# A change to a kernel

A Trainium2 kernel in raw Bass. Each change is traced through the code before it is run; then its result is given, and at the end why.

## The inputs

From the reference program:

~~~python
D_MODEL = 1024
BATCH = 1
SEQ = 512
DEPTH = 1
HEAD_DIM = 64
A_HEADS = 4
IDX_HEADS = 8
IDX_DIM = 32
DSA_TOPK_MAX = 256
B_HEADS = 4
B_KV_HEADS = 2
WINDOW = 128
C_HEADS = 4
MOBA_BLOCK = 256
MOBA_TOPK = 3
MOBA_Q_CHUNK = 64
D_HEADS = 4
Q_BLOCK = 128
N_BRANCH = 4
BRANCH_WIDTH = 4 * HEAD_DIM
PEER_HEADS = 8
N_KEYS = 128
N_EXPERTS = N_KEYS * N_KEYS
PEER_QDIM = 128
PEER_TOPK = 16
PEER_CHUNK = 128
LN_EPS = 1e-5
NEG_INF = -1e30
DEEPNORM_ALPHA = (2 * DEPTH) ** 0.25
DEEPNORM_BETA = (8 * DEPTH) ** -0.25
IN_WIDTHS = (
    A_HEADS * HEAD_DIM, HEAD_DIM, HEAD_DIM,
    IDX_HEADS * IDX_DIM, IDX_DIM, IDX_HEADS,
    B_HEADS * HEAD_DIM, B_KV_HEADS * HEAD_DIM, B_KV_HEADS * HEAD_DIM,
    C_HEADS * HEAD_DIM, C_HEADS * HEAD_DIM, C_HEADS * HEAD_DIM,
    D_HEADS * HEAD_DIM, D_HEADS * HEAD_DIM, D_HEADS * HEAD_DIM,
    N_BRANCH * D_MODEL,
)
IN_COLS = sum(IN_WIDTHS)
V_COLUMN_GROUPS = (2, 8, 11, 14)
kernel_name = 'hybrid_dsa_swa_moba_stickbreak_peer'
def setup_inputs(seed: int = 0) -> dict:
    key = jax.random.key(seed)
    ks = jax.random.split(key, 13)
    nrm = lambda k, shape: jax.random.normal(k, shape, jnp.float32)
    x = nrm(ks[0], (BATCH, SEQ, D_MODEL))
    bounds = np.concatenate([[0], np.cumsum(IN_WIDTHS)])
    col_scale = np.ones((IN_COLS,), np.float32)
    for gi in V_COLUMN_GROUPS:
        col_scale[bounds[gi]:bounds[gi + 1]] = DEEPNORM_BETA
    w_in = nrm(ks[1], (DEPTH, D_MODEL, IN_COLS)) * (D_MODEL ** -0.5) * jnp.asarray(col_scale)
    w_branch = nrm(ks[2], (DEPTH, N_BRANCH, BRANCH_WIDTH, D_MODEL)) * (BRANCH_WIDTH ** -0.5 * DEEPNORM_BETA)
    w_out = nrm(ks[3], (DEPTH, D_MODEL, D_MODEL)) * (D_MODEL ** -0.5 * DEEPNORM_BETA)
    attn_sinks = 0.5 * nrm(ks[4], (DEPTH, B_HEADS))
    ln1_g = 1.0 + 0.02 * nrm(ks[5], (DEPTH, D_MODEL))
    ln1_b = 0.02 * nrm(ks[6], (DEPTH, D_MODEL))
    peer_wq = nrm(ks[7], (DEPTH, D_MODEL, PEER_HEADS * PEER_QDIM)) * (D_MODEL ** -0.5)
    peer_subkeys = nrm(ks[8], (DEPTH, PEER_HEADS, 2, N_KEYS, PEER_QDIM // 2)) * ((PEER_QDIM // 2) ** -0.5)
    peer_u = nrm(ks[9], (DEPTH, N_EXPERTS, D_MODEL)) * (D_MODEL ** -0.5 * DEEPNORM_BETA)
    peer_v = nrm(ks[10], (DEPTH, N_EXPERTS, D_MODEL)) * ((PEER_HEADS * PEER_TOPK) ** -0.5 * DEEPNORM_BETA)
    ln2_g = 1.0 + 0.02 * nrm(ks[11], (DEPTH, D_MODEL))
    ln2_b = 0.02 * nrm(ks[12], (DEPTH, D_MODEL))
    return {'x': x, 'w_in': w_in, 'w_branch': w_branch, 'w_out': w_out, 'attn_sinks': attn_sinks,
            'ln1_g': ln1_g, 'ln1_b': ln1_b, 'peer_wq': peer_wq, 'peer_subkeys': peer_subkeys,
            'peer_u': peer_u, 'peer_v': peer_v, 'ln2_g': ln2_g, 'ln2_b': ln2_b}
def setup_inputs(seed=0):
    import zlib
    import numpy as np
    out = dict(_drawn_inputs(seed))
    spreads = {}
    factors = {'attn_sinks': 8.0,
     'ln1_g': 2.697,
     'ln1_b': 2.731,
     'peer_wq': 4.89,
     'peer_subkeys': 4.872,
     'peer_u': 5.183,
     'peer_v': 4.875,
     'ln2_g': 2.827,
     'ln2_b': 2.887}
    for name, (base, spread) in spreads.items():
        noise = np.random.default_rng([zlib.crc32(name.encode()), seed]).standard_normal(out[name].shape)
        drawn = base * np.exp(spread * noise) if base else spread * noise
        out[name] = jnp.asarray(drawn.astype(out[name].dtype))
    for name, factor in factors.items():
        out[name] = (out[name] * factor).astype(out[name].dtype)
    return out
~~~

## The kernel

This version passes the check below. Parts that the changes do not touch are left out, as marked.

~~~python
import concourse.bass as bass
from concourse import mybir
F32 = mybir.dt.float32
F32R = mybir.dt.float32r
U32 = mybir.dt.uint32
ALU = mybir.AluOpType
ACT = mybir.ActivationFunctionType
P = 128
S = 512
NT = S // P
DM = 1024
KC = DM // P
# ... lines 13 to 18 left out
EH, EK = 8, 16
NK = 128
# ... lines 21 to 32 left out
U_WQ = U_OUT + KC
U_EXP = U_WQ + KC
U_VAL = U_EXP + P
U_END = U_VAL + P
RAW = 4
HI_AHEAD = 3
WARM = 16
LO_AHEAD = 2
TOK = 32
# ... lines 42 to 68 stand in the diff
        [("B", h) for h in (0, 2, 1, 3)] + [("A", h) for h in range(NH)]
Y_SLOT = {"A": 0, "B": 2, "C": 4, "D": 6}
SET = {"C": 0, "B": 0, "D": 6, "A": 6}
# ... lines 72 to 105 left out
def peer_block(nc, xT, x_rows, w_units, u_units, v_rows, u_rows, sinks, ln1_g, ln1_b, subk, ln2_g, ln2_b,
               gelu_d, gate_d, out):
    base = 16512
    def at(name, kb, shape, dt=F32):
        return nc.alloc_sbuf_tensor_at(name, shape, dt, offset=base + int(kb * 1024))
    raw = at("raw", 0, [P, RAW, DM])
    w_hi = at("w_hi", 16, [P, RAW, DM], F32R)
    w_lo = at("w_lo", 32, [P, RAW, DM], F32R)
    tok_hi = at("tok_hi", 48, [P, KC, S], F32R)
    tok_lo = at("tok_lo", 64, [P, KC, S], F32R)
    R = 80
# ... lines 117 to 134 left out
    iota = at("iota", R + 124, [P, P])
    small = at("small", R + 124.5, [P, 160])
# ... lines 137 to 170 left out
    c_top = at("c_top", R + 10, [P, EH, EK])
    c_pos = at("c_pos", R + 10.5, [P, EH, EK], U32)
    c_row = at("c_row", R + 11, [P, EH * EK])
    c_col = at("c_col", R + 11.5, [P, EH * EK])
    c_line, c_low, c_eight = (at(f"c_part{i}", R + 4 + 0.5 * i, [P, EH * EK], U32) for i in range(3))
    c_last, c_second, c_other = (at(f"c_part{i}", R + 4 + 0.5 * i, [P, EH * EK]) for i in range(3, 6))
    pick = at("pick", R + 12, [P, 3, P])
    g_T = at("g_T", R + 14.5, [P, P])
    g_sum = at("g_sum", R + 15.5, [P, 2, EH])
    match = at("match", R + 0, [P, 4, 4, P])
    left = at("left", R + 16, [P, 4, 4, P])
# ... lines 182 to 187 stand in the diff
    w_own = at("w_own", R + 123, [P, P])
    u_got = [at(f"u_got{i}", R + kb, [P, DM]) for i, kb in enumerate((36, 40, 116, 44, 48))]
    v_got = [at(f"v_got{i}", R + 84 + 4 * i, [P, DM]) for i in range(V_SLOTS)]
    own = [at(f"own{i}", R + 108 + 4 * i, [P, DM]) for i in range(2)]
    gate_in = [at("gate_in0", R + 0, [P, NB, GATE_GROUP, TOK]), at("gate_in1", 48, [P, NB, GATE_GROUP, TOK])]
    gelu_in = [at(f"gelu_in{i}", R + 56 + 6 * i, [P, GELU_GROUP, DT]) for i in range(2)]
    gh_hi = at("gh_hi", R + 24, [P, 4, DT], F32R)
    gh_lo = at("gh_lo", R + 30, [P, 4, DT], F32R)
    gh = at("gh", R + 52, [P, 2, DT])
    ln2_gt = at("ln2_gt", 72, [P, DM])
    ln2_bt = at("ln2_bt", 76, [P, DM])
    ps = nc.alloc_psum_tensor("ps", [P, 8, S], F32)
    def sem(name):
        return nc.alloc_semaphore(name)
    const_in, kidx_in, xtok_in, ln_in, sk_in, ln2_in, out_done = (sem(n) for n in (
        "const_in", "kidx_in", "xtok_in", "ln_in", "sk_in", "ln2_in", "out_done"))
    x_in = [sem(f"x_in{i}") for i in range(4)]
    raw_in = [sem(f"raw_in{i}") for i in range(RAW)]
    hi_done, lo_done, unit_done, bank_read = (sem(n) for n in ("hi_done", "lo_done", "unit_done", "bank_read"))
    x_hi, x_lo, consts, const_step, dve_step = (sem(n) for n in (
        "x_hi", "x_lo", "consts", "const_step", "dve_step"))
    score_full, relu_done, idx_added = (sem(n) for n in ("score_full", "relu_done", "idx_added"))
    item_scores, item_read, t_full, t_read_act, t_read_dve, vt_full, vt_read = (sem(n) for n in (
        "item_scores", "item_read", "t_full", "t_read_act", "t_read_dve", "vt_full", "vt_read"))
    nbias_set, exp_done, sink_exp, probs_set = (sem(n) for n in ("nbias_set", "exp_done", "sink_exp", "probs_set"))
    masked_set, abs_set, stick_exp, stick_ln, softplus_set, keep_hi_set, keep_lo_set, signs_set, weight_exp = (sem(n) for n in (
        "masked_set", "abs_set", "stick_exp", "stick_ln", "softplus_set", "keep_hi_set", "keep_lo_set", "signs_set", "weight_exp"))
    pv_done, y_set = sem("pv_done"), sem("y_set")
    y_hi_set, y_lo_set, sig_kept, branch_full, prod_set, merge_step, m_hi_set, m_set = (sem(n) for n in (
        "y_hi_set", "y_lo_set", "sig_kept", "branch_full", "prod_set", "merge_step", "m_hi_set", "m_set"))
    mix_full, norm1_set = sem("mix_full"), sem("norm1_set")
    ffn_full, norm2_set, scaled2_set, last_set = (sem(n) for n in ("ffn_full", "norm2_set", "scaled2_set", "last_set"))
    var_set, std_set, h_set, hT_full, hT_hi, hT_lo = (sem(n) for n in (
        "var_set", "std_set", "h_set", "hT_full", "hT_hi", "hT_lo"))
    sk_zero, sk_hi_set, sk_lo_set, q_hi_set, q_lo_set, sub_full, sub_set = (sem(n) for n in (
        "sk_zero", "sk_hi_set", "sk_lo_set", "q_hi_set", "q_lo_set", "sub_full", "sub_set"))
    lo_pool, lo_dve = sem("lo_pool"), sem("lo_dve")
    gelu_out = [sem(f"gelu_out{i}") for i in range(2)]
    route_step, gexp_in, gexp_done, pick_set, pickT_full, pickT_set = (sem(n) for n in (
        "route_step", "gexp_in", "gexp_done", "pick_set", "pickT_full", "pickT_set"))
# ... lines 228 to 233 stand in the diff
    v_in = [sem(f"v_in{i}") for i in range(V_SLOTS)]
    gate_back = [sem(f"gate_back{i}") for i in range(2)]
    gelu_back = [sem(f"gelu_back{i}") for i in range(2)]
    gh_set, gh_hi_set, gh_lo_set, var2_set, std2_set, out_set, shift_set, last_full, last_times_g = (sem(n) for n in (
        "gh_set", "gh_hi_set", "gh_lo_set", "var2_set", "std2_set", "out_set", "shift_set", "last_full", "last_times_g"))
    def wait_lo(engine, n):
# ... lines 240 to 250 stand in the diff
        return (wq_lo if U_WQ <= n < U_WQ + RAW else w_lo)[:, n % RAW, :]
    def pair_slot(p):
        return Y_SLOT[HEADS[2 * p][0]] + p % 2
# ... lines 254 to 259 left out
    with nc.Block() as block:
        @block.sync
        def _(sp):
            def load_unit(n, src):
                if n >= RAW:
                    wait_lo(sp, n - RAW)
                sp.dma_start(raw[:, n % RAW, :], src).then_inc(raw_in[n % RAW], 16)
            load_unit(0, w_units[0])
            for i in range(4):
                sp.dma_start(x_raw[:, 2 * i:2 * i + 2, :], xT[:, 2 * i:2 * i + 2, :]).then_inc(x_in[i], 16)
            for n in range(1, RAW):
                load_unit(n, w_units[n])
            sp.dma_start(sink_t, sinks.to_broadcast([P, NH])).then_inc(const_in, 16)
            for n in range(RAW, U_OUT):
                load_unit(n, w_units[n])
                if n == U_OUT - 6:
                    sp.wait_ge(y_lo_set, 8)
                    sp.dma_start(x_tok[:], x_rows.rearrange("(t p) d -> p t d", p=P)).then_inc(xtok_in, 16)
            for n in range(U_OUT, U_OUT + 4):
                load_unit(n, w_units[n])
            sp.wait_ge(unit_done, U_OUT)
            sp.dma_start(ln_g[:], ln1_g.to_broadcast([P, DM])).then_inc(ln_in, 16)
            sp.dma_start(ln_b[:], ln1_b.to_broadcast([P, DM])).then_inc(ln_in, 16)
            sp.wait_ge(sk_zero, 1)
# ... lines 284 to 288 left out
            def load_gates(g, part):
                if g >= 2:
                    sp.wait_ge(gh_set, GATE_GROUP * (g - 1))
                slot = g % 2
                if g == 0:
                    half = GATE_GROUP // 2
                    first = (P - KEPT, 0)[part]
                    sp.dma_start(gate_in[slot][:, :, half * part:half * part + half, :],
                                 gate_d[:, :, first:first + half, :].rearrange("b p j t -> p b j t"))\
                        .then_inc(gate_back[slot], 16)
                else:
                    first = GATE_GROUP * g - KEPT
                    sp.dma_start(gate_in[slot][:, 3 * part:3 * part + 3, :, :],
                                 gate_d[3 * part:3 * part + 3, :, first:first + GATE_GROUP, :]
                                 .rearrange("b p j t -> p b j t")).then_inc(gate_back[slot], 16)
            def load_gelu(m):
                sp.wait_ge(gh_set, GELU_GROUP * (m - 1))
                for s in range(2):
                    sp.wait_ge(gelu_out[s], 16 * (2 * m - 2))
# ... lines 308 to 319 stand in the diff
            for j in range(P):
                load_unit(U_VAL + j, v_rows[:, (j - KEPT) % P, :])
                if j == 5:
                    sp.wait_ge(unit_done, U_VAL)
                    sp.dma_start(ln2_gt[:], ln2_g.to_broadcast([P, DM])).then_inc(ln2_in, 16)
                    sp.dma_start(ln2_bt[:], ln2_b.to_broadcast([P, DM])).then_inc(ln2_in, 16)
# ... lines 326 to 330 left out
            for t in range(NT):
                if t < NT - 1:
                    sp.wait_ge(out_set, t + 1)
                    sp.dma_start(out[t * P:(t + 1) * P, :], x_tok[:, t, :]).then_inc(out_done, 16)
            for a in range(2):
                cols = slice(S * a, S * a + S)
                sp.wait_ge(last_set, a + 1)
                sp.dma_start(out[(NT - 1) * P:NT * P, cols], x_tok[:, NT - 1, cols]).then_inc(out_done, 16)
            sp.wait_ge(out_done, 16 * (NT + 1))
        @block.gpsimd
        def _(pool):
# ... lines 342 to 346 left out
            def select(t, op, fill, base, pattern, mult):
                link(pool.affine_select(out=t, in_=t, compare_op=op, fill=fill, base=base, pattern=pattern,
                                        channel_multiplier=mult))
            def split_lo(n, in_loop=0):
                pool.wait_ge(hi_done, in_loop + n + 1)
                pool.tensor_tensor(lo_of(n), raw[:, n % RAW, :], hi_of(n).bitcast(F32),
                                   ALU.subtract).then_inc(lo_done, 1)
            def times_g(t, g_tile, norm_sem, done):
                pool.wait_ge(norm_sem, t + 1)
                pool.tensor_tensor(x_tok[:, t, :], x_tok[:, t, :], g_tile[:], ALU.mult).then_inc(done, 1)
# ... lines 357 to 365 left out
            link(pool.iota(dist_w[:], pattern=[[-1, 2 * P]], base=P, channel_multiplier=1, **exact))
# ... lines 367 to 370 left out
            select(hide[:], ALU.is_gt, -BIG, 0, [[1, P]], -1)
            split_lo(3)
# ... lines 373 to 378 stand in the diff
                    pool.wait_ge(sk_hi_set, 1)
                    pool.tensor_tensor(sk_lo[:], sk_raw[:], sk_hi[:].bitcast(F32), ALU.subtract)\
# ... lines 381 to 385 left out
            def expert_lo(k):
                n = U_EXP + k + LO_AHEAD
                pool.wait_ge(hi_done, n + 1)
                pool.tensor_tensor(w_lo[:, n % RAW, :], raw[:, n % RAW, :], w_hi[:, n % RAW, :].bitcast(F32),
                                   ALU.subtract).then_inc(lo_pool, 1)
            def get_u(e):
# ... lines 392 to 398 stand in the diff
            def get_v(e):
                if e >= V_SLOTS:
                    pool.wait_ge(fma_done, e - V_SLOTS + 1)
# ... lines 402 to 422 stand in the diff
            for t in range(NT - 1):
                times_g(t, ln2_gt, norm2_set, scaled2_set)
                pool.wait_ge(scaled2_set, t + 1)
                pool.tensor_tensor(x_tok[:, t, :], x_tok[:, t, :], ln2_bt[:], ALU.add).then_inc(out_set, 1)
        @block.scalar
        def _(act):
            def split_hi(n):
                act.wait_ge(raw_in[n % RAW], 16 * (n // RAW + 1))
                if U_WQ <= n < U_WQ + RAW:
                    act.wait_ge(prod_set, 4 * KC)
                elif U_WQ + RAW <= n < U_EXP:
                    act.wait_ge(unit_done, n - 2 * RAW + 1)
                elif n >= RAW:
                    act.wait_ge(unit_done, n - RAW + 1)
                act.activation(hi_of(n), raw[:, n % RAW, :], ACT.Copy).then_inc(hi_done, 1)
# ... lines 438 to 442 left out
            def v_to_tokens(n):
                act.wait_ge(vt_full, V_ORDER.index(n) + 1)
# ... lines 445 to 591 left out
            for f in range(16):
                act.wait_ge(sub_full, f + 1)
                act.activation(sub[:, f // 4, S * (f % 4):S * (f % 4) + S], ps[:, 2 + f % 4, :], ACT.Copy)\
                    .then_inc(sub_set, 1)
            def gelu_of(j):
                act.wait_ge(unit_done, U_EXP + j + 1)
                kept = j - (P - KEPT)
                if kept >= 0:
                    to = gelu_in[kept // GELU_GROUP][:, kept % GELU_GROUP, :]
                    act.activation(to, ps[:, j % 2, 0:DT], ACT.Gelu).then_inc(bank_read, 1)
                else:
                    if j >= 2:
                        act.wait_ge(gelu_out[j % 2], 16 * (j // 2))
                    act.activation(gelu_t[:, j % 2, :], ps[:, j % 2, 0:DT], ACT.Gelu).then_inc(bank_read, 1)
                    act.wait_ge(bank_read, BANK_EXP + j + 1)
                    act.dma_start(gelu_d[:, j, :], gelu_t[:, j % 2, :]).then_inc(gelu_out[j % 2], 16)
            def expert_unit(j):
                split_hi(U_EXP + j + HI_AHEAD)
                gelu_of(j)
            def scale_match(q):
                s, quad = q % 4, q % 32
                act.wait_ge(match_set, q + 1)
                act.wait_ge(pickT_set, q // 32 + 1)
                for t in range(4):
                    tok = slice(4 * quad + t, 4 * quad + t + 1)
                    ins = act.activation(right[:, s, t, :], match[:, s, t, :], ACT.Copy, scale=g_T[:, tok])
                ins.then_inc(right_act, 1)
# ... lines 619 to 624 stand in the diff
                               ps[:, 2 + q % 3, :].rearrange("p (t j) -> p j t", t=4), ACT.Copy).then_inc(gate_read, 1)
                if quad == 7:
# ... lines 627 to 633 stand in the diff
                act.activation(pick[:, 2, :], pick[:, 2, :], ACT.Exp).then_inc(gexp_done, 1)
            for k in range(FIRST_UNITS):
                expert_unit(k)
                if k == FIRST_UNITS - 4:
# ... lines 638 to 659 stand in the diff
                act.activation(x_tok[:, t, :], x_tok[:, t, :], ACT.Identity, scale=rstd[:, t:t + 1],
                               bias=newton[:, t:t + 1]).then_inc(norm2_set, 1)
            def gh_high(j):
                act.wait_ge(gh_set, j + 1)
                if j >= 4:
                    act.wait_ge(unit_done, U_VAL + j - 3)
                act.activation(gh_hi[:, j % 4, :], gh[:, j % 2, :], ACT.Copy).then_inc(gh_hi_set, 1)
# ... lines 667 to 674 stand in the diff
            act.activation(h_own[:], h_own[:], ACT.Gelu).then_inc(own_gelu, 1)
            for j in range(P):
                if U_VAL + j + HI_AHEAD < U_END:
                    split_hi(U_VAL + j + HI_AHEAD)
# ... lines 679 to 686 left out
        def _(dve):
# ... lines 688 to 692 left out
            for c in range(0, KC, 2):
                dve.wait_ge(x_hi, c // 2 + 1)
                dve.tensor_tensor(tok_lo[:, c:c + 2, :], x_raw[:, c:c + 2, :], tok_hi[:, c:c + 2, :].bitcast(F32),
                                  ALU.subtract).then_inc(x_lo, 1)
# ... lines 697 to 701 left out
            for s in range(3 * IH):
# ... lines 703 to 709 left out
                else:
                    ins = dve.scalar_tensor_tensor(acc, tmp[:, s % 2, :n], w, acc, ALU.mult, ALU.add)
# ... lines 712 to 724 left out
            def scores(s):
# ... lines 726 to 754 left out
                else:
                    first, last = slice(0, i * P), slice(i * P, n)
# ... lines 757 to 763 left out
            def scores_end(s):
                kind, i = kind_of(s), s % 4
                n = keys_of(kind, i)[1]
                if kind != "D":
# ... lines 768 to 772 left out
                    for ab in range(2):
                        dve.tensor_scalar(row[s % 2][:, ab, :n], row[s % 2][:, ab, :n], rinv[:, ab, i:i + 1],
                                          None, ALU.mult).then_inc(probs_set, 1)
                else:
# ... lines 777 to 779 left out
                    dve.scalar_tensor_tensor(softplus[:, :, :n], ps[:, 2:4, :n], 0.0, logs[:, :, :n],
                                             ALU.max, ALU.add).then_inc(softplus_set, 1)
                    dve.wait_ge(softplus_set, s - 8 + 1)
                    dve.scalar_tensor_tensor(logs[:, :, :n], ps[:, 2:4, :n], 0.0, logs[:, :, :n],
                                             ALU.min, ALU.subtract).then_inc(item_read, 1)
# ... lines 785 to 795 left out
            def keep_low(s):
                n = keys_of("D", s % 4)[1]
                dve.wait_ge(keep_hi_set, s - 8 + 1)
                dve.tensor_tensor(keep_lo[s % 2][:, :, :n], row[s % 2][:, :, :n], keep_hi[s % 2][:, :, :n].bitcast(F32),
                                  ALU.subtract).then_inc(keep_lo_set, 1)
# ... lines 801 to 826 left out
            def gated(c, k):
# ... lines 828 to 830 left out
                else:
                    dve.wait_ge(unit_done, N_ATT + MERGE.index(("branch", c)) + 1)
# ... lines 833 to 836 left out
                to = branch_bank(c, n) if n in (0, 3) else prod[n][:]
                dve.tensor_tensor(to, branch_bank(c, n), gates[:, (4 * c + n) % 16, :], ALU.mult).then_inc(prod_set, 1)
            def merged_low(c):
                dve.wait_ge(m_hi_set, c + 1)
                dve.tensor_tensor(m_lo[:, c, :], merged(c), m_hi[:, c, :].bitcast(F32), ALU.subtract).then_inc(m_set, 1)
            for c in range(KC):
# ... lines 843 to 849 left out
                dve.tensor_tensor(branch_bank(c, 3), branch_bank(c, 3), prod[2][:], ALU.add).then_inc(merge_step, 1)
# ... lines 851 to 853 left out
                dve.tensor_tensor(prod[1][:], branch_bank(c, 0), prod[1][:], ALU.add).then_inc(merge_step, 1)
                dve.wait_ge(merge_step, 3 * c + 2)
                dve.tensor_tensor(merged(c), branch_bank(c, 3), prod[1][:], ALU.add).then_inc(merge_step, 1)
# ... lines 857 to 863 left out
            def norm_first(t, meanwhile=lambda: None):
# ... lines 865 to 873 left out
                dve.tensor_scalar(var_eps[:, one], mean_var[:, t, 1:2], EPS, None, ALU.add).then_inc(var_set, 1)
                dve.scalar_tensor_tensor(z, z, mean_var[:, t, 0:1], ln_g[:], ALU.subtract, ALU.mult).then_inc(norm1_set, 1)
# ... lines 876 to 879 left out
                dve.scalar_tensor_tensor(x_tok[:, t, :], z, rstd[:, one], ln_b[:], ALU.mult, ALU.add).then_inc(h_set, 1)
            def norm_last():
# ... lines 882 to 889 left out
                dve.tensor_scalar(var_eps[:, one], mean_var[:, t, 1:2], EPS, None, ALU.add).then_inc(var2_set, 1)
                z = ps[:, 2 * t:2 * t + 2, :].rearrange("p a n -> p (a n)")
                dve.scalar_tensor_tensor(z, z, mean_var[:, t, 0:1], ln2_gt[:], ALU.subtract, ALU.mult).then_inc(last_times_g, 1)
# ... lines 893 to 895 left out
                for a in range(2):
                    cols = slice(S * a, S * a + S)
                    dve.scalar_tensor_tensor(x_tok[:, t, cols], ps[:, 2 * t + a, :], rstd[:, one], ln2_bt[:, cols],
                                             ALU.mult, ALU.add).then_inc(last_set, 1)
            def hT_low(t):
                dve.wait_ge(hT_hi, t + 1)
                dve.tensor_tensor(tok_lo[:, :, t * P:(t + 1) * P],
                                  ps[:, 2 * t:2 * t + 2, :].rearrange("p a (c q) -> p (a c) q", c=4),
                                  tok_hi[:, :, t * P:(t + 1) * P].bitcast(F32), ALU.subtract).then_inc(hT_lo, 1)
# ... lines 905 to 917 left out
            for h in range(EH):
                dve.wait_ge(q_hi_set, h + 1)
                dve.tensor_tensor(q_lo[:, h, :], ps[:, h, :], q_hi[:, h, :].bitcast(F32), ALU.subtract)\
                    .then_inc(q_lo_set, 1)
            n_step = [0]
            def settled(ins):
                n_step[0] += 1
                ins.then_inc(route_step, 1)
                dve.wait_ge(route_step, n_step[0])
            def value_lo(k):
                n = U_VAL + k + LO_AHEAD
# ... lines 929 to 934 stand in the diff
                    out=u_got[e % U_SLOTS][:], in0=u_got[e % U_SLOTS][:], in1=ps[:, 6:8, :].rearrange("p a n -> p (a n)"), scale=1.0, scalar=0.0,
                    op0=ALU.mult, op1=ALU.add, accum_out=h_own[:, e:e + 1]).then_inc(dot_done, 1)
            def fma(e):
                dve.wait_ge(v_in[e % V_SLOTS], 16 * (e // V_SLOTS + 1))
                if e < 2:
                    dve.tensor_scalar(own[e][:], v_got[e % V_SLOTS][:], w_own[:, e:e + 1], None, ALU.mult)\
                        .then_inc(fma_done, 1)
                else:
                    dve.wait_ge(fma_done, e - 1)
                    dve.scalar_tensor_tensor(own[e % 2][:], v_got[e % V_SLOTS][:], w_own[:, e:e + 1], own[e % 2][:],
                                             ALU.mult, ALU.add).then_inc(fma_done, 1)
            def route(b, dots_here=lambda: None):
# ... lines 947 to 951 left out
                settled(ins)
                for h, p in halves:
                    ins = dve.max_index(i_top[:, h, p, 0:8], s_top[:, h, p, 0:8], work[:, h, p, :])
                settled(ins)
                for h, p in halves:
                    ins = dve.match_replace(work[:, h, p, :], s_top[:, h, p, 0:8], work[:, h, p, :], TAKEN)
                settled(ins)
                for h, p in halves:
                    ins = dve.max(s_top[:, h, p, 8:16], work[:, h, p, :])
                settled(ins)
# ... lines 962 to 969 stand in the diff
                dve.tensor_tensor(cand[:, :, 2:9, :], s1[:, :, 1:8].unsqueeze(3).to_broadcast([P, EH, 7, 8]),
                                  s2[:, :, 0:8].unsqueeze(2).to_broadcast([P, EH, 7, 8]), ALU.add)
                settled(dve.tensor_tensor(cand[:, :, 9, :], s1[:, :, 8:16], s2[:, :, 0:1].to_broadcast([P, EH, 8]),
                                          ALU.add))
# ... lines 974 to 977 left out
                settled(ins)
# ... lines 979 to 987 left out
                dve.tensor_tensor(pick[:, 2, :].rearrange("p (h k) -> p h k", h=EH), c_top[:],
                                  c_top[:, :, 0:1].to_broadcast([P, EH, EK]), ALU.subtract).then_inc(gexp_in, 1)
                for h in range(EH):
                    ins = dve.max_index(c_pos[:, h, 8:16], c_top[:, h, 8:16], rows[:, h, :])
                settled(ins)
                pos = c_pos[:].rearrange("p h k -> p (h k)")
                dve.tensor_scalar(c_line[:], pos, 3, None, ALU.logical_shift_right)
                dve.tensor_scalar(c_low[:], pos, 7, None, ALU.bitwise_and)
                settled(dve.tensor_scalar(c_eight[:], pos, 7, 8, ALU.bitwise_and, ALU.bitwise_or))
                dve.scalar_tensor_tensor(c_last[:], c_line[:], 9.0, c_eight[:], ALU.is_equal, ALU.mult)
                dve.scalar_tensor_tensor(c_second[:], c_line[:], 1.0, c_eight[:], ALU.is_equal, ALU.mult)
                settled(dve.scalar_tensor_tensor(c_other[:], c_line[:], 9.0, c_low[:], ALU.is_lt, ALU.mult))
                dve.scalar_tensor_tensor(c_row[:], c_line[:], -1.0, c_last[:], ALU.add, ALU.max)
# ... lines 1001 to 1008 stand in the diff
                                              iota[:, 0:EK].unsqueeze(1).to_broadcast([P, EH * EK, EK]),
                                              ALU.is_equal))
                    by_head = hot.rearrange("p (h k) c -> p h k c", h=EH)
                    settled(dve.tensor_tensor(by_head, by_head,
                                              i_top[:, :, p, :].unsqueeze(2).to_broadcast([P, EH, EK, EK]), ALU.mult))
                    settled(dve.tensor_reduce(pick[:, p, :], hot, mybir.AxisListType.X, ALU.add))
                    dots_here()
# ... lines 1016 to 1033 stand in the diff
                if q >= 4:
                    dve.wait_ge(gate_full, q - 3)
                first, second, gate = (ps[:, 5, a * P + 4 * quad:a * P + 4 * quad + 4].unsqueeze(2).to_broadcast([P, 4, P])
                                       for a in range(3))
                numbers = iota[:].unsqueeze(1).to_broadcast([P, 4, P])
                dve.tensor_tensor(left[:, s, :, :], numbers, first, ALU.is_equal)
                dve.tensor_tensor(match[:, s, :, :], numbers, second, ALU.is_equal).then_inc(match_set, 1)
                if right_by(q)[0] == "dve":
                    dve.wait_ge(match_set, q + 1)
                    dve.tensor_tensor(right[:, s, :, :], match[:, s, :, :], gate, ALU.mult).then_inc(right_dve, 1)
# ... lines 1044 to 1057 left out
            def gh_low(j):
                dve.wait_ge(gh_hi_set, j + 1)
                dve.tensor_tensor(gh_lo[:, j % 4, :], gh[:, j % 2, :], gh_hi[:, j % 4, :].bitcast(F32),
                                  ALU.subtract).then_inc(gh_lo_set, 1)
# ... lines 1062 to 1070 left out
            def settle_tile(t):
# ... lines 1072 to 1076 left out
                dve.tensor_scalar(var_eps[:, one], mean_var[:, t, 1:2], EPS, None, ALU.add).then_inc(var2_set, 1)
# ... lines 1078 to 1081 left out
            dots, fmas = [0], [0]
            def dots_to(n):
                while dots[0] < min(n, P):
                    dot(dots[0])
                    dots[0] += 1
            def fmas_to(n):
                while fmas[0] < min(n, P):
                    if fmas[0] == 0:
                        dve.wait_ge(own_gelu, 1)
                        settled(dve.tensor_tensor(w_own[:], g_own[:], h_own[:], ALU.mult))
                    fma(fmas[0])
                    fmas[0] += 1
            dve.wait_ge(q_lo_set, EH)
            dve.tensor_copy(ps[:, 6:8, :].rearrange("p a n -> p (a n)"), x_tok[:, 0, :]).then_inc(own_x, 1)
# ... lines 1096 to 1109 stand in the diff
                            dve.wait_ge(gelu_out[i], 16 * (P - KEPT) // 2)
                    times_gelu(j - (P - 3))
                dots_to(dots_by(j))
                if j >= P - 2:
                    gh_low(j - (P - 2))
            for j in range(P):
                if j + LO_AHEAD < P:
# ... lines 1117 to 1131 left out
        def _(pe):
# ... lines 1133 to 1136 left out
            def project(n, bank):
# ... lines 1138 to 1140 left out
                to = ps[:, bank, 0:DT] if n >= U_EXP else ps[:, bank, :]
# ... lines 1142 to 1146 left out
            def att_ready(n):
                if n >= 2:
                    pe.wait_ge(bank_read, n - 1)
                if n - 2 in V_UNITS:
                    pe.wait_ge(vt_read, V_ORDER.index(n - 2) + 1)
# ... lines 1152 to 1169 left out
            def scores(s):
# ... lines 1171 to 1179 left out
                k0, n = keys_of(kind, i)
# ... lines 1181 to 1196 left out
            def weights(s):
# ... lines 1198 to 1200 left out
                if kind == "D":
# ... lines 1202 to 1204 left out
                    for kt in range(i + 1):
                        to = ps[:, 4 + kt // 2, 2 * P * (kt % 2):2 * P * (kt % 2) + 2 * P].rearrange("p (b q) -> p b q", b=2)
# ... lines 1207 to 1217 left out
            def outputs(s):
# ... lines 1219 to 1226 left out
                k0, n = keys_of(kind, i)
# ... lines 1228 to 1263 left out
            def first_unit():
                pe.wait_ge(hi_done, 1)
# ... lines 1266 to 1280 left out
            def second_unit():
                att_ready(1)
                pe.wait_ge(hi_done, 2)
# ... lines 1284 to 1431 left out
            for f in range(16):
# ... lines 1433 to 1435 left out
                for a in range(2):
                    h = 2 * (f % 4) + a
                    tile_ = slice(t * P, (t + 1) * P)
                    last = three(ps[:, 2 + f % 4, 2 * NK * a:2 * NK * a + 2 * NK], q_hi[:, h, tile_], q_lo[:, h, tile_],
                                 sk_hi[:, h, :], sk_lo[:, h, :], True, True)
                last.then_inc(sub_full, 1)
            def expert_unit(j):
                if j >= 2:
# ... lines 1444 to 1450 stand in the diff
            def gates_of(q):
                s = q % 4
                by, count = right_by(q)
                pe.wait_ge(right_act if by == "act" else right_dve, count)
                if q >= 3:
                    pe.wait_ge(gate_read, q - 2)
                for t in range(4):
                    last = pe.matmul(ps[:, 2 + q % 3, t * P:(t + 1) * P], left[:, s, t, :], right[:, s, t, :],
                                     start=True, stop=True)
                last.then_inc(gate_full, 1)
            for j in range(1, FIRST_UNITS):
                expert_unit(j)
# ... lines 1463 to 1474 stand in the diff
                n = U_VAL + j
                wait_lo(pe, n)
# ... lines 1477 to 1480 left out
            pe.wait_ge(gate_read, N_QUAD)
# ... lines 1482 to 1511 left out
    for kind, k in UNITS:
        units.append(_unit(next(proj) if kind == "proj" else gate[k]))
    for kind, c in MERGE:
# ... lines 1515 to 1538 left out
    args.append(nc.dram_tensor("gate_d", (NB, P, P, TOK), F32, kind="Internal").ap())
# ... lines 1540 to 1543 left out
~~~

## The check

Each version is built for the chip and then run in the instruction-level simulator with its race detector on. The run must end, and the outputs must be finite and agree with the reference within bounds. A version can fail by a data race, a semaphore race, a deadlock, NaN or inf, wrong values, a read of memory that it has not written, or a refusal by the build. The simulator fills memory that was never written with NaN and refuses most reads of bytes that still belong to an earlier tile. The race detector takes semaphore waits and drains, with what follows from them, as order. Queue order serves between TensorE's matmuls and transposes, except in the row-tile case below; on another engine it does not order a compute instruction's write after an earlier compute instruction's read, whatever the distance. It also counts as data races, when nothing orders them, two engines on one PSUM bank and 32-partition quadrant, reads included; two matmuls from different row tiles of one tiling mode into one bank and quadrant; and two Pool instructions in which different Q7 cores both read or both write the same 16 partitions, the cores being counted from each operand's start partition. A wait on an engine's compute instruction covers its earlier compute instructions. Most reads of SBUF or PSUM bytes last written under another tensor's name are refused, padding included.

## Change 1, to the kernel above

~~~diff
--- before.py
+++ after.py
@@ -42,27 +42,35 @@
 BANK_EXP = N_ATT + 16
 DT = S - P
 NB = DT // TOK
-N_QUAD = DT // 4
-FIRST_UNITS, ROUTE_UNITS, MARK_UNITS = 16, 14, 16
-TAIL = FIRST_UNITS + 3 * (ROUTE_UNITS + MARK_UNITS)
-ROUTE_DOTS, MARK_DOTS = (3, 6, 6), 30
+PUT_TOK = P
+PUT_BODIES = PUT_TOK // TOK
+N_QUAD = (DT - PUT_TOK) // 4
+FIRST_UNITS, ROUTE_UNITS, MARK_UNITS = 16, 14, 26
+MARK_AT = {2: FIRST_UNITS + 2 * ROUTE_UNITS, 3: FIRST_UNITS + 3 * ROUTE_UNITS + MARK_UNITS}
+ROUTE_AT = {1: FIRST_UNITS, 2: FIRST_UNITS + ROUTE_UNITS, 3: MARK_AT[2] + MARK_UNITS}
+TAIL = MARK_AT[3] + MARK_UNITS
+PACE = {"dots": ((FIRST_UNITS + 6, 0), (ROUTE_AT[2], 3), (MARK_AT[2], 7), (ROUTE_AT[3], 45), (MARK_AT[3], 50),
+                 (TAIL, 90), (P - 4, P)),
+        "puts": ((ROUTE_AT[2] + 1, 0), (MARK_AT[2], 13), (ROUTE_AT[3], 59), (MARK_AT[3], 72), (TAIL, 118),
+                 (TAIL + 5, P))}
 U_SLOTS, V_SLOTS = 5, 6
 FMA_START, FMA_END = 2, P - 12
 KEPT = 8
 GATE_GROUP, GELU_GROUP = 16, 4
-def routed_at(j):
-    return FIRST_UNITS + (j - 1) * (ROUTE_UNITS + MARK_UNITS)
-def dots_before(b):
-    return sum(ROUTE_DOTS[:b]) + MARK_DOTS * b
+def by_unit(kind, k):
+    points = PACE[kind]
+    for (k0, n0), (k1, n1) in zip(points, points[1:]):
+        if k < k1:
+            return n0 + max(0, n1 - n0) * max(0, k + 1 - k0) // (k1 - k0)
+    return points[-1][1]
 def dots_by(k):
-    if k < FIRST_UNITS:
-        return 0
-    b, at = divmod(k - FIRST_UNITS, ROUTE_UNITS + MARK_UNITS)
-    if k >= TAIL:
-        return min(P, dots_before(3) + (P - dots_before(3)) * (k - TAIL + 1) // (P - TAIL - 4))
-    if at < ROUTE_UNITS:
-        return dots_before(b) + ROUTE_DOTS[b] * max(0, at - 6) // (ROUTE_UNITS - 7)
-    return dots_before(b) + ROUTE_DOTS[b] + MARK_DOTS * (at - ROUTE_UNITS + 1) // MARK_UNITS
+    return by_unit("dots", k)
+def quads_in(k):
+    return range(32 * k // MARK_UNITS, 32 * (k + 1) // MARK_UNITS)
+def low_on_dve(k):
+    return MARK_AT[2] <= k < ROUTE_AT[3] and k % 3 > 0 or MARK_AT[3] <= k < TAIL and k % 3 > 0 or TAIL <= k < P
+LOW_DVE = [k for k in range(P) if low_on_dve(k)]
+LOW_POOL = [k for k in range(P) if not low_on_dve(k)]
 def right_by(q):
     return ("dve", q // 4 + 1) if q % 4 == 3 else ("act", q + 1 - (q + 1) // 4)
 HEADS = [("C", h) for h in range(NH)] + [("D", h) for h in range(NH)] + \
@@ -182,6 +190,11 @@
     right = at("right", R + 24, [P, 4, 4, P])
     gelu_t = at("gelu_t", R + 32, [P, 2, DT])
     stage = [at(f"stage{i}", R + 84 + 16 * i, [P, P, TOK]) for i in range(2)]
+    zero = at("zero", R + 84, [P, P // 4 * TOK])
+    put_at = at("put_at", R + 123.5, [P, P], U32)
+    g_put = at("g_put", R + 125.25, [P, P])
+    lane, part = (small[:, 130 + i:131 + i].bitcast(U32) for i in range(2))
+    first_at = small[:, 132:133]
     eid = at("eid", R + 121.5, [P, P], U32)
     g_own = at("g_own", R + 122, [P, P])
     h_own = at("h_own", R + 122.5, [P, P])
@@ -228,6 +241,8 @@
     match_set, right_act, right_dve, gate_full, gate_read = (sem(n) for n in (
         "match_set", "right_act", "right_dve", "gate_full", "gate_read"))
     stage_out = [sem(f"stage_out{i}") for i in range(2)]
+    lane_set, zero_set, zeros_out, put_set, put_out = (sem(n) for n in (
+        "lane_set", "zero_set", "zeros_out", "put_set", "put_out"))
     eid_set, dot_done, own_gelu, fma_done, own_x = (sem(n) for n in (
         "eid_set", "dot_done", "own_gelu", "fma_done", "own_x"))
     u_in = [sem(f"u_in{i}") for i in range(U_SLOTS)]
@@ -240,11 +255,13 @@
         if n < U_EXP + LO_AHEAD:
             engine.wait_ge(lo_done, n + 1)
         else:
-            first = U_EXP + LO_AHEAD
-            if n < first + P:
-                engine.wait_ge(lo_pool, n - first + 1)
+            k = n - U_EXP - LO_AHEAD
+            if k >= P:
+                engine.wait_ge(lo_dve, len(LOW_DVE) + k - P + 1)
+            elif low_on_dve(k):
+                engine.wait_ge(lo_dve, LOW_DVE.index(k) + 1)
             else:
-                engine.wait_ge(lo_dve, n - first - P + 1)
+                engine.wait_ge(lo_pool, LOW_POOL.index(k) + 1)
     def hi_of(n):
         return (wq_hi if U_WQ <= n < U_WQ + RAW else w_hi)[:, n % RAW, :]
     def lo_of(n):
@@ -308,12 +325,21 @@
                 first = GELU_GROUP * m - KEPT
                 sp.dma_start(gelu_in[m % 2][:], gelu_d[:, first:first + GELU_GROUP, :])\
                     .then_inc(gelu_back[m % 2], 16)
+            def clear_gates(i):
+                body, line = i // 4, P // 4 * (i % 4)
+                if i == 0:
+                    sp.wait_ge(zero_set, 1)
+                sp.dma_start(gate_d[body, :, line:line + P // 4, :].rearrange("p j t -> p (j t)"), zero[:])\
+                    .then_inc(zeros_out, 16)
             for j in range(P):
                 load_unit(U_EXP + j, u_units[j])
+                if 8 <= j < 8 + 4 * PUT_BODIES:
+                    clear_gates(j - 8)
                 if j == P - 8:
                     sp.wait_ge(gate_read, N_QUAD)
                     for s in range(2):
-                        sp.wait_ge(stage_out[s], 16 * (NB // 2))
+                        sp.wait_ge(stage_out[s], 16 * (NB - PUT_BODIES) // 2)
+                    sp.wait_ge(put_out, 16 * P)
                     load_gates(0, 0)
                 if j == P - 4:
                     load_gates(0, 1)
@@ -373,6 +399,7 @@
             link(pool.memset(neg_after[:], -1.0))
             select(neg_after[:], ALU.is_gt, 0.0, 0, [[-1, P]], 1)
             link(pool.memset(neg_ones[:], -1.0))
+            pool.iota(lane, pattern=[[0, 1]], base=0, channel_multiplier=1).then_inc(lane_set, 1)
             pool.iota(iota[:], pattern=[[1, P]], base=0, channel_multiplier=0, **exact).then_inc(consts, 1)
             for n in range(4, U_EXP + LO_AHEAD):
                 if n == U_WQ + RAW:
@@ -392,7 +419,7 @@
                 if e >= U_SLOTS:
                     pool.wait_ge(dot_done, e - U_SLOTS + 1)
                 elif e == 3:
-                    pool.wait_ge(pick_set, 2)
+                    pool.wait_ge(put_set, 1)
                 pool.indirect_dma_start(
                     out=u_got[e % U_SLOTS][:], out_offset=None, in_=u_rows,
                     in_offset=bass.IndirectOffsetOnAxis(ap=eid[:, e:e + 1], axis=0)).then_inc(u_in[e % U_SLOTS], 16)
@@ -402,21 +429,40 @@
                 pool.indirect_dma_start(
                     out=v_got[e % V_SLOTS][:], out_offset=None, in_=v_rows.rearrange("p a d -> (p a) d"),
                     in_offset=bass.IndirectOffsetOnAxis(ap=eid[:, e:e + 1], axis=0)).then_inc(v_in[e % V_SLOTS], 16)
-            got = [0]
+            def put_gate(e):
+                if e == 0:
+                    pool.wait_ge(zeros_out, 16 * 4 * PUT_BODIES)
+                    pool.wait_ge(put_set, 1)
+                elif e % EK == 0:
+                    pool.wait_ge(put_out, 16 * e)
+                pool.indirect_dma_start(
+                    out=gate_d.rearrange("b p j (t o) -> (b p j t) o", o=1),
+                    out_offset=bass.IndirectOffsetOnAxis(ap=put_at[:, e:e + 1], axis=0),
+                    in_=g_put[:, e:e + 1], in_offset=None, compute_op=ALU.add).then_inc(put_out, 16)
+            got, put = [0], [0]
+            def puts_to(n):
+                while put[0] < min(n, P):
+                    put_gate(put[0])
+                    put[0] += 1
             def rows_to(n):
                 while got[0] < min(n, P):
                     get_u(got[0])
                     got[0] += 1
             for k in range(FIRST_UNITS):
+                if k == 4:
+                    pool.wait_ge(sub_full, 16)
+                    pool.memset(zero[:], 0.0).then_inc(zero_set, 1)
                 expert_lo(k)
             pool.wait_ge(eid_set, 1)
             rows_to(3)
             for k in range(FIRST_UNITS, P):
-                expert_lo(k)
+                if not low_on_dve(k):
+                    expert_lo(k)
                 rows_to(dots_by(k - 1) + U_SLOTS if k >= FIRST_UNITS + ROUTE_UNITS else 3)
+                puts_to(by_unit("puts", k))
             rows_to(P)
             for s in range(2):
-                pool.wait_ge(stage_out[s], 16 * (NB // 2))
+                pool.wait_ge(stage_out[s], 16 * (NB - PUT_BODIES) // 2)
             for e in range(P):
                 get_v(e)
             pool.wait_ge(ln2_in, 32)
@@ -619,6 +665,8 @@
             def take_gates(q):
                 body, quad = q // 8, q % 8
                 act.wait_ge(gate_full, q + 1)
+                if q == 0:
+                    act.wait_ge(zeros_out, 16 * 4 * PUT_BODIES)
                 if quad == 0 and body >= 2:
                     act.wait_ge(stage_out[body % 2], 16 * (body // 2))
                 act.activation(stage[body % 2][:, :, 4 * quad:4 * quad + 4],
@@ -627,7 +675,7 @@
                     store_gates(body)
             def store_gates(body):
                 act.wait_ge(gate_read, 8 * body + 8)
-                act.dma_start(gate_d[body].rearrange("p j t -> p (j t)"),
+                act.dma_start(gate_d[PUT_BODIES + body].rearrange("p j t -> p (j t)"),
                               stage[body % 2][:].rearrange("p j t -> p (j t)")).then_inc(stage_out[body % 2], 16)
             def gate_exp(b):
                 act.wait_ge(gexp_in, b + 1)
@@ -638,22 +686,20 @@
                     gate_exp(0)
             for b in range(1, NT):
                 for k in range(ROUTE_UNITS):
-                    expert_unit(routed_at(b) + k)
-                    if k == 0 and b > 1:
-                        take_gates(32 * (b - 1) - 2)
-                        take_gates(32 * (b - 1) - 1)
+                    expert_unit(ROUTE_AT[b] + k)
+                    if k == 0 and b == 3:
+                        for quad in quads_in(MARK_UNITS - 1):
+                            take_gates(quad)
                     if k == ROUTE_UNITS - 3:
                         gate_exp(b)
-                for k in range(MARK_UNITS):
-                    j, q = routed_at(b) + ROUTE_UNITS + k, 32 * (b - 1) + 2 * k
-                    if k > 0:
-                        take_gates(q - 2)
-                        take_gates(q - 1)
-                    split_hi(U_EXP + j + HI_AHEAD)
-                    for quad in (q, q + 1):
-                        if right_by(quad)[0] == "act":
-                            scale_match(quad)
-                    gelu_of(j)
+                for k in range(MARK_UNITS if b > 1 else 0):
+                    for quad in quads_in(k - 1) if k > 0 else ():
+                        take_gates(32 * (b - 2) + quad)
+                    split_hi(U_EXP + MARK_AT[b] + k + HI_AHEAD)
+                    for quad in quads_in(k):
+                        if right_by(32 * (b - 2) + quad)[0] == "act":
+                            scale_match(32 * (b - 2) + quad)
+                    gelu_of(MARK_AT[b] + k)
             def finish_norm(t):
                 root(t, var2_set, std2_set)
                 act.wait_ge(shift_set, t + 1)
@@ -667,8 +713,8 @@
             for j in range(TAIL, P):
                 expert_unit(j)
                 if j == TAIL:
-                    take_gates(N_QUAD - 2)
-                    take_gates(N_QUAD - 1)
+                    for quad in quads_in(MARK_UNITS - 1):
+                        take_gates(32 + quad)
                 if j >= P - 3:
                     gh_high(j - (P - 3))
             act.wait_ge(dot_done, P)
@@ -929,6 +975,11 @@
                 dve.wait_ge(hi_done, n + 1)
                 dve.tensor_tensor(w_lo[:, n % RAW, :], raw[:, n % RAW, :], w_hi[:, n % RAW, :].bitcast(F32),
                                   ALU.subtract).then_inc(lo_dve, 1)
+            def unit_lo(k):
+                n = U_EXP + k + LO_AHEAD
+                dve.wait_ge(hi_done, n + 1)
+                dve.tensor_tensor(w_lo[:, n % RAW, :], raw[:, n % RAW, :], w_hi[:, n % RAW, :].bitcast(F32),
+                                  ALU.subtract).then_inc(lo_dve, 1)
             def dot(e):
                 dve.wait_ge(u_in[e % U_SLOTS], 16 * (e // U_SLOTS + 1))
                 dve.tensor_tensor_reduce(
@@ -962,8 +1013,8 @@
                 for h, p in halves:
                     ins = dve.max_index(i_top[:, h, p, 8:16], s_top[:, h, p, 8:16], work[:, h, p, :])
                 settled(ins)
-                if b > 1:
-                    dve.wait_ge(gate_full, 32 * (b - 1))
+                if b == 3:
+                    dve.wait_ge(gate_full, 32)
                 s1, s2 = s_top[:, :, 0, :], s_top[:, :, 1, :]
                 dve.tensor_tensor(cand[:, :, 0:2, :].rearrange("p h a c -> p h (a c)"),
                                   s1[:, :, 0:1].to_broadcast([P, EH, EK]), s2, ALU.add)
@@ -1001,8 +1052,8 @@
                 settled(dve.tensor_tensor(c_col[:], c_second[:], c_other[:], ALU.max))
                 if b == 0:
                     dve.wait_ge(sub_set, 16)
-                elif b > 1:
-                    dve.wait_ge(gate_read, 32 * (b - 1))
+                elif b == 3:
+                    dve.wait_ge(gate_read, 32)
                 hot = ps[:, 2:6, :].rearrange("p a (k c) -> p (a k) c", c=EK)
                 for p, rank in ((0, c_row), (1, c_col)):
                     settled(dve.tensor_tensor(hot, rank[:].unsqueeze(2).to_broadcast([P, EH * EK, EK]),
@@ -1016,18 +1067,24 @@
                 if b == 0:
                     dve.scalar_tensor_tensor(eid[:], pick[:, 0, :], float(NK), pick[:, 1, :], ALU.mult, ALU.add)\
                         .then_inc(eid_set, 1)
+                if b == 1:
+                    dve.wait_ge(lane_set, 1)
+                    settled(dve.tensor_scalar(part, lane, 5, None, ALU.logical_shift_right))
+                    dve.scalar_tensor_tensor(first_at, part, float(P * P * TOK - TOK), lane, ALU.mult, ALU.add)
+                    settled(dve.scalar_tensor_tensor(c_row[:], pick[:, 0, :], float(NK), pick[:, 1, :], ALU.mult, ALU.add))
+                    dve.tensor_scalar(put_at[:], c_row[:], float(TOK), first_at, ALU.mult, ALU.add)
                 dve.wait_ge(gexp_done, b + 1)
                 g = pick[:, 2, :].rearrange("p (h k) -> p h k", h=EH)
                 settled(dve.tensor_reduce(g_sum[:, 0, :], g, mybir.AxisListType.X, ALU.add))
                 settled(dve.reciprocal(g_sum[:, 1, :], g_sum[:, 0, :]))
-                to = g_own if b == 0 else pick[:, 2, :]
-                dve.tensor_tensor(to[:].rearrange("p (h k) -> p h k", h=EH), g,
+                to = (g_own[:], g_put[:], pick[:, 2, :], pick[:, 2, :])[b]
+                dve.tensor_tensor(to.rearrange("p (h k) -> p h k", h=EH), g,
                                   g_sum[:, 1, :].unsqueeze(2).to_broadcast([P, EH, EK]), ALU.mult)\
-                    .then_inc(pick_set, 1)
+                    .then_inc(put_set if b == 1 else pick_set, 1)
             def spread_picks(b):
-                dve.wait_ge(pickT_full, b)
-                if b > 1:
-                    dve.wait_ge(gate_full, 32 * (b - 1))
+                dve.wait_ge(pickT_full, b - 1)
+                if b == 3:
+                    dve.wait_ge(gate_full, 32)
                 dve.tensor_copy(g_T[:], ps[:, 5, 2 * P:3 * P]).then_inc(pickT_set, 1)
             def mark(q):
                 s, quad = q % 4, q % 32
@@ -1096,14 +1153,19 @@
             route(0)
             dve.wait_ge(own_x, 1)
             for b in range(1, NT):
-                parts = iter([dots_before(b - 1) + ROUTE_DOTS[b - 1] * i // 3 for i in (1, 2, 3)])
+                parts = iter([dots_by(ROUTE_AT[b] + ROUTE_UNITS * i // 3 - 1) for i in (1, 2, 3)])
                 route(b, lambda: dots_to(next(parts)))
+                if b == 1:
+                    continue
                 spread_picks(b)
                 for k in range(MARK_UNITS):
-                    for quad in (2 * k, 2 * k + 1):
-                        mark(32 * (b - 1) + quad)
-                    dots_to(dots_by(routed_at(b) + ROUTE_UNITS + k))
+                    if low_on_dve(MARK_AT[b] + k):
+                        unit_lo(MARK_AT[b] + k)
+                    for quad in quads_in(k):
+                        mark(32 * (b - 2) + quad)
+                    dots_to(dots_by(MARK_AT[b] + k))
             for j in range(TAIL, P):
+                unit_lo(j)
                 if j >= P - 3:
                     if j == P - 3:
                         for i in range(2):
@@ -1444,7 +1506,7 @@
                     pe.wait_ge(bank_read, BANK_EXP + j - 1)
                 project(U_EXP + j, j % 2)
             def turn_picks(b):
-                pe.wait_ge(pick_set, b + 1)
+                pe.wait_ge(pick_set, b)
                 for k in range(3):
                     last = pe.transpose(ps[:, 5, k * P:(k + 1) * P], pick[:, k, :], ident[:])
                 last.then_inc(pickT_full, 1)
@@ -1463,12 +1525,14 @@
             pe.wait_ge(sub_set, 16)
             for b in range(1, NT):
                 for k in range(ROUTE_UNITS):
-                    expert_unit(routed_at(b) + k)
+                    expert_unit(ROUTE_AT[b] + k)
+                if b == 1:
+                    continue
                 turn_picks(b)
                 for k in range(MARK_UNITS):
-                    expert_unit(routed_at(b) + ROUTE_UNITS + k)
-                    for quad in (2 * k, 2 * k + 1):
-                        gates_of(32 * (b - 1) + quad)
+                    expert_unit(MARK_AT[b] + k)
+                    for quad in quads_in(k):
+                        gates_of(32 * (b - 2) + quad)
             for j in range(TAIL, P):
                 expert_unit(j)
             def value_unit(j):
~~~

### Trace

**Step 1. The hunks.**
1. Constants: `PUT_TOK=128`, `PUT_BODIES=4`, `N_QUAD=(384-128)/4=64`, new unit schedule, `quads_in`, `low_on_dve`.
2. New tensors `zero`, `put_at`, `g_put`; columns 130 to 132 of `small`.
3. Semaphores `lane_set, zero_set, zeros_out, put_set, put_out`.
4. `wait_lo` splits between `lo_pool` and `lo_dve`.
5. SP: `clear_gates`, and a new `put_out` wait before `load_gates`.
6. Pool: iota into `lane`, memset of `zero`, accumulating scatters `put_gate`, fewer `expert_lo`.
7. ACT: `take_gates` waits `zeros_out`; stores go to `gate_d[PUT_BODIES + body]`; new loops.
8. DVE: `unit_lo`; route 1 computes `put_at` and `g_put`; marking only for b of 2 and 3.
9. PE: pick counts shift by one; b of 1 skips `turn_picks`.

**Step 2. Schedule numbers.** `ROUTE_AT`={16,30,70}, `MARK_AT`={44,84}, `TAIL`=110. `quads_in(0)`=[0], `quads_in(13)`=[16], `quads_in(25)`=[30,31]; the 26 ranges tile 0..31. PE, DVE and ACT all use `32*(b-2)+quad`. ACT takes unit k-1's quads in unit k, quads 30 and 31 after unit 70, and 62 and 63 after unit 110. All 64 are taken once, in order.

**Step 3. Space.** `zero` is 32·32·4 = 4096 bytes, R+84 to R+88, inside `stage0`. `put_at` is R+123.5 to R+124, between `w_own` and `iota`. `small` ends at R+125.125, and `g_put` spans R+125.25 to R+125.75. The end is 16512 + 205.75·1024 = 227200 bytes, below 229376. Other users of `small` columns 130 to 132 are in lines left out.

**Step 4. Who owns R+84 before the memset?** Pool runs `wait_ge(sub_full, 16)` before `memset(zero)`. The earlier owner is left out. In the old kernel `stage` filled R+84..R+116 while `sub` was still needed by later routes, so `sub` does not lie there; PE operands of the sub matmuls are covered by the wait. Could this wait hang Pool at k=4? The sub matmuls precede PE's `range(1, FIRST_UNITS)` loop, and ACT's sub copies precede its expert units, so neither needs `expert_lo(4)`. Not a hang on the printed lines.

**Step 5. Clearing.** SP runs `clear_gates(0)` at j=8 and `clear_gates(15)` at j=23, covering bodies 0..3 in quarters: [128,1024] onto [128,1024]. Total `zeros_out` is 256. Pool waits 256 at e=0; ACT waits 256 at q=0 before writing `stage0` over `zero`. Both waits are the full sum. `v_got` comes after `stage_out`, hence later still.

**Step 6. Are the addresses right?** `gate_d` is (12,128,128,32). For token l in the tile, the flat index is `(l>>5)·P·P·TOK + expert·TOK + (l&31)`. The code forms `first_at = part*(P*P*TOK-TOK)+lane`, and since lane = 32·part + t this equals the wanted term. Then `put_at = c_row*32 + first_at`, below 2^21 and so exact in fp32. The store of marked tiles moves to bodies 4..11, tokens 256..511. The layout agrees.

**Step 7. DVE hazards in that arithmetic.** `part` is settled before `first_at`; the settled `c_row` instruction comes after `first_at`, so its wait covers both. `pick[:,0:2]` was settled by the reduces. `put_at` precedes two settled instructions. `lane` is read after `lane_set`. `g_put` increments `put_set`, and Pool's wait on it covers `put_at`. Shift on U32, STT with U32 inputs and a [P,1] fp32 pointer scalar are legal forms; the DMA page allows accumulation from GpSimd.

**Step 8. Do scatters collide?** Within one DMA, 128 lanes are 128 tokens, thus distinct elements. One head's 16 experts are distinct for a token; different heads may repeat one. At `e % EK == 0` Pool waits `put_out >= 16*e`, exactly the sum of all DMAs issued so far, so no later DMA can fill the count. Last wait: e=112, 1792. That meets the skill's warning that an accumulate beside another access of the same bytes must wait. ACT's stores touch bodies 4..11 only, disjoint from puts. Whether the detector resolves indirect addresses or takes the whole declared output is not shown; this remains the largest doubt.

**Step 9. Readers of `gate_d`.** SP at j=120 waits `gate_read` 64, `stage_out` 16·8//2 = 64 each (four stores per slot), and `put_out` 2048, then loads. `by_unit("puts",114)` = 118+10·5//5 = 128, so Pool issues the last put at k=114, needing dots through `dots_by(113)`; DVE's `unit_lo(113)` needs unit 115, loaded before SP stalls. No cycle.

**Step 10. Pick counts.** `pick_set` is 1 after route 0, 2 after route 2, 3 after route 3; `turn_picks(b)` waits b. `pickT_full` becomes 1 and 2, matching `b-1`; `pickT_set` matches `q//32+1`. Bank 5: route 2's `hot` finishes before `pick_set` 2; marks of b=2 read bank 5 before DVE reaches `pick_set` 3. Route 3 waits `gate_full` 32 and `gate_read` 32 before reusing banks 2 to 5. Route 2 overwrites `pick` after many settled steps, so route 1's last read is covered. `get_u(3)` changes `pick_set` 2 for `put_set` 1, the same DVE event.

**Step 11. Split of the low parts.** DVE issues `unit_lo` in increasing k, Pool `expert_lo` likewise, so list indices equal counts. `value_lo(0)` is index P and maps to `len(LOW_DVE)+1`. `hi_done` n+1 follows ACT's wait on `unit_done` n-3, so slot n%4 of `w_lo` is free. SP reloads `raw` after the right engine's subtraction.

**Step 12. Deadlock over low parts.** PE unit 46 needs `lo(44)`, made by DVE after `spread_picks(2)`, which follows PE unit 43, needing only Pool's `lo(41)`. `unit_lo(k)` needs ACT's split at unit k-1, which needs PE unit k-2 and its gates, marked two trips earlier. At the end, `unit_lo(126)` needs ACT unit 125, before `gh_high(0)`; `gh_set` 1 comes from DVE j=125. `unit_lo(127)` needs ACT unit 126, after `gh_high(0)`. It proceeds.

**Step 13. Rows against dots.** Route 1 asks dots 0, 1, 3, within `rows_to(3)`. Pool k=30 asks 8 rows: `get_u(3)` waits `put_set`, `get_u(7)` waits dot 3. Route 1 needs `gate_exp(1)` after ACT unit 27, needing `lo(25)`, already done. Route 2's dots end at 7, below 8. Route 3's end at 50, and Pool k=70 has asked 45+5 = 50. The tail asks at most three dots more per unit, under five slots.

**Step 14. Weighing.** No certain fault was found. The riskiest new access is the accumulating scatter into `gate_d`, closed for real addresses by `pool.wait_ge(put_out, 16 * e)` and `sp.wait_ge(put_out, 16 * P)`. The remaining risks are a conservative race report there, and the left-out owners of R+84 and `small`. The forecast is that it passes.

Verdict before the run: it passes the check (chance of passing: 70 in 100).

### Result

The version passed the check. It also gave the right result on a Trainium2 chip.

## Why change 1 passed

A near version deadlocked:

~~~text
DeadlockException: Deadlock detected!
simulate(): machine quiescent with 52 timeline(s) still parked — deadlock:
  core 0 I-13375: parked on SemWait { wait: SyncWait { sync_type: semaphore, id: 176, ant_name: Some("lo_pool"), wait_mode: sem_ge_imm, wait_value: Some(32), wait_reg: None }, receive_overhead_ns: 29 }
  core 0 I-13392
~~~

From that version to this one:

~~~diff
--- before.py
+++ after.py
@@ -420,5 +420,5 @@
                     pool.wait_ge(dot_done, e - U_SLOTS + 1)
                 elif e == 3:
-                    pool.wait_ge(pick_set, 2)
+                    pool.wait_ge(put_set, 1)
                 pool.indirect_dma_start(
                     out=u_got[e % U_SLOTS][:], out_offset=None, in_=u_rows,
~~~

The easiest place to break was the gate on the fourth gathered row. Route 1 now ends with `.then_inc(put_set if b == 1 else pick_set, 1)`, so `pick_set` is 1 after route 0 and reaches 2 only after route 2. `get_u(3)` needs route 1's end, and `pool.wait_ge(put_set, 1)` names exactly that.

The near version waited for `pick_set` 2. Pool first calls `get_u(3)` at k=30, where `dots_by(29) + U_SLOTS` is 8, just after `expert_lo(30)`, the 31st increment of `lo_pool`. Pool stops there. The message shows an instruction parked on `lo_pool` at 32, the increment `expert_lo(31)` would give. It does not name the waiter's engine or the Pool instruction.

Route 2 cannot end without Pool. Its first `dots_to` asks for `dots_by(33)` = 4 dots, and dot 3 needs the row that `get_u(3)` fetches. Its `gate_exp(2)` also follows ACT unit 41, which needs `lo(39)`. Either closes the cycle.

In the kernel before the change, route 1 itself raised `pick_set` to 2, so the same wait was sound. The deciding rule comes from the code: a counted wait must be met by increments that do not depend on what the waiter issues after that wait.

The trace in hindsight. The forecast was right. Steps 10 and 13 decided it. Step 10 recounted `pick_set` as 1, 2, 3 and saw `put_set` 1 as the event that `pick_set` 2 used to mark. Step 13 ran `get_u(3)` at k=30 against route 1, whose `gate_exp(1)` needs only `lo(25)`.

Step 4 rested on a guess about left-out owners of R+84, and step 3 left other users of the `small` columns open; step 8 doubted how the detector treats indirect scatters. The passing check settles all three for the simulator, and the chip run gave the right result.

To carry over. When a change moves one stage's increment to a new semaphore, recount every wait on the old one, and follow what the later increment now needs from the waiting engine.
